# A change to a kernel

A Trainium2 kernel in Tile for eight cores. Each change is traced through the code before it is run; then its result is given, and at the end why.

## The inputs

From the reference program:

~~~python
D_MODEL = 2048
BATCH = 1
SEQ = 256
DEPTH = 2
N_MIXERS = 2
N_CONV_LAYERS = (DEPTH + 1) // 2
N_RWKV_LAYERS = DEPTH // 2
CONV_WIDTH = 3
HEAD_SIZE = 64
N_HEADS = D_MODEL // HEAD_SIZE
D_DECAY_LORA = 96
D_AAA_LORA = 96
D_GATE_LORA = 256
D_FF = 5632
RMS_EPS = 1e-6
GN_EPS = 64e-5
L2_EPS = 1e-12
kernel_name = "hybrid_shortconv_rwkv7_convffn"
_first_inputs = setup_float32
_narrow_inputs = setup_float32
~~~

## The kernel

This version passes the check below. Parts that the changes do not touch are left out, as marked.

~~~python
from concourse import mybir
import concourse.bass as bass
ALU = mybir.AluOpType
AF = mybir.ActivationFunctionType
BF = mybir.dt.bfloat16
F32 = mybir.dt.float32
I32 = mybir.dt.int32
AXX = mybir.AxisListType.X
G = [list(range(8))]
AX = ("core_a", "core_b", "hbm")
D = 2048
KD = 16
# ... lines 13 to 68 left out
class Eng:
    def __init__(self, plan, eng, name, lazy):
        self._p, self._e, self._n, self._lazy = plan, eng, name, lazy
    def __getattr__(self, f):
# ... lines 73 to 75 left out
        def call(*a, **k):
# ... lines 77 to 87 left out
            elif self._n == "DVE":
# ... lines 89 to 99 left out
def kernel(tc, ins, outs):
# ... lines 101 to 103 left out
    V, S, P, T = (Eng(plan, e, n, False) for e, n in engs)
    v, s_, p_, t_ = (Eng(plan, e, n, True) for e, n in engs)
# ... lines 106 to 109 left out
    with ExitStack() as es:
        const = es.enter_context(tc.sbuf_pool(name="const", bufs=1))
        wts = es.enter_context(tc.sbuf_pool(name="wts", bufs=1))
        acts = es.enter_context(tc.sbuf_pool(name="acts", bufs=1))
        ex = es.enter_context(tc.sbuf_pool(name="ex", bufs=2))
        wk = es.enter_context(tc.sbuf_pool(name="wk", bufs=2))
        sm = es.enter_context(tc.sbuf_pool(name="sm", bufs=2))
        dr = es.enter_context(tc.tile_pool(name="dr", bufs=1, space=bass.MemoryType.DRAM))
        pps = es.enter_context(tc.psum_pool(name="pps", bufs=1))
        rings = {}
        def ring(name, dt, n):
            t = pps.tile([128, 512 if dt == F32 else 1024], dt, tag=name, bufs=n, name=name)
# ... lines 122 to 125 left out
            q.append(k)
# ... lines 127 to 129 left out
        def abank(dt=F32, h=0):
            return ring(f"ax_{h}", dt, 1)
        def tbank(dt=F32):
            return ring("tx", dt, 2)
        ident = const.tile([128, 128], BF, name="ident")
        V.memset(ident[:], 1.0)
        P.affine_select(out=ident[:], in_=ident[:], pattern=[[-1, 128]], compare_op=ALU.is_equal, fill=0.0,
                        base=0, channel_multiplier=1)
        slots = {}
        def wtile(shape, dt, tag, name):
            t = wts.tile(shape, dt, tag=tag, name=name)
            k = plan.key(t[:])
            if tag in slots:
                plan.used[k] = plan.last.get(slots[tag], 0.0)
# ... lines 144 to 157 stand in the diff
        V.memset(vr4[:], 0.0)
        chain = []
        def wdma(dst, src, paced=True):
            i = nc.sync.dma_start(out=dst, in_=src)
            n = 2 * free_size(dst) * 128 / 330e3
            k = plan.key(dst)
            plan.dma = max(plan.dma, plan.used.get(k, 0.0)) + n
            plan.ready[k] = ("DMA", plan.dma + 2.0)
            if paced and len(chain) >= 3:
                tc.add_manual_dep(i.ins, chain[-3].name,
                                  mybir.DependencyInfo(mybir.DependencyClass.Sync, mybir.DependencyReason.DATA),
                                  reason="pace")
            chain.append(i.ins)
        def kp(ap):
            return ap.rearrange("(k p) c -> p k c", p=128)
        xpad = dr.tile([8, D], BF, name="xpad")
        zrow = ex.tile([1, D], BF, tag="big", bufs=5, name="zrow")
        V.memset(zrow[:], 0.0)
        vr5 = vrs[:6, 4, :]
        P.dma_start(out=vr5[:], in_=ins["sc_conv"][0].rearrange("t (m c) -> (t m) c", c=128))
        P.dma_start(out=xpad[0:1, :], in_=zrow[:])
        P.dma_start(out=xpad[1:8, :], in_=ins["x"][0, 15:127:16, :])
        for n, nm in enumerate(("rw_w0", "rw_a0", "rw_kk", "rw_ka", "rw_gn_g", "rw_gn_b")):
            P.dma_start(out=vr3[6 + 2 * n:8 + 2 * n, :], in_=ins[nm].rearrange("a (m c) -> (a m) c", c=128))
        P.dma_start(out=vr3[18:20, :], in_=ins["rw_rk"][0].rearrange("(m q) c -> m (q c)", q=2))
        vr2 = vrs[:96, 1, :]
        for g, (j0, n) in enumerate(((1, 1), (4, 2), (2, 1), (0, 1), (3, 1))):
            r0 = (0, 1, 3, 4, 5)[g] * 16
            P.dma_start(out=vr2[r0:r0 + 16 * n, :], in_=ins["rw_mu"][0, j0:j0 + n].rearrange("j (k c) -> (j k) c", c=128))
        Win = wtile([128, KD, 768], BF, "wA", "Win")
        for j in (1, 2, 0):
            for kh in range(2):
                wdma(Win[:, 8 * kh:8 * kh + 8, 256 * j:256 * j + 256],
                     kp(ins["sc_w_in"][0, 1024 * kh:1024 * kh + 1024, bass.ds(pid * 256 + 2048 * j, 256)]), False)
        Wout = wtile([128, 2, D], BF, "wo", "wout")
        wdma(Wout[:], kp(ins["sc_w_out"][0]), False)
        x17s = []
        for h in range(2):
            x17 = ex.tile([32, D], BF, tag="big", bufs=5, name="x17")
            x17s.append(x17)
            if h == 0:
                nc.sync.dma_start(out=x17[0:1, :], in_=xpad[bass.ds(pid, 1), :])
                nc.sync.dma_start(out=x17[1:17, :], in_=ins["x"][0, bass.ds(pid * 16, 16), :])
            else:
                nc.sync.dma_start(out=x17[0:17, :], in_=ins["x"][0, bass.ds(pid * 16 + 127, 17), :])
        fc = ins["ffn_conv"].rearrange("l t c -> (l t) c")
        fb = ins["ffn_conv_b"]
        small = []
        for gu in range(2):
            b0 = 48 * gu
            o = pid * FL + 5632 * gu
            for dst, src in ((vr4[b0:b0 + 30, :], fc[:, bass.ds(o, 640)].rearrange("a (m c) -> a m c", c=128)),
                             (vr4[30:36, 64 * gu:64 * gu + 64], fc[:, bass.ds(o + 640, 64)]),
                             (vr4[b0 + 36:b0 + 46, :], fb[:, bass.ds(o, 640)].rearrange("a (m c) -> a m c", c=128)),
                             (vr4[46:48, 64 * gu:64 * gu + 64], fb[:, bass.ds(o + 640, 64)])):
                small.append(lambda dst=dst, src=src: nc.sync.dma_start(out=dst, in_=src))
# ... lines 214 to 227 left out
            w = wtile([128, 6, D], BF, "wD", name)
# ... lines 229 to 254 left out
        P.affine_select(out=nup[:], in_=nup[:], pattern=[[1, 128]], compare_op=ALU.is_gt, fill=0.0,
                        base=0, channel_multiplier=-1)
        nlo = const.tile([128, 128], BF, name="nlo")
        P.memset(nlo[:], -1.0)
        P.affine_select(out=nlo[:], in_=nlo[:], pattern=[[-1, 128]], compare_op=ALU.is_gt, fill=0.0,
                        base=0, channel_multiplier=1)
        iup = const.tile([128, 128], BF, name="iup")
        P.memset(iup[:], 1.0)
        P.affine_select(out=iup[:], in_=iup[:], pattern=[[1, 128]], compare_op=ALU.is_ge, fill=0.0,
                        base=0, channel_multiplier=-1)
        m_dT = const.tile([128, 128], BF, name="m_dT")
        P.tensor_tensor(out=m_dT[:], in0=nup[:], in1=b8[:], op=ALU.mult)
        m_d = const.tile([128, 128], BF, name="m_d")
        P.tensor_tensor(out=m_d[:], in0=nlo[:], in1=b8[:], op=ALU.mult)
        m_l3 = const.tile([128, 128], BF, name="m_l3")
        P.tensor_tensor(out=m_l3[:], in0=nlo[:], in1=b32[:], op=ALU.mult)
        m_l2 = const.tile([128, 128], BF, name="m_l2")
        P.tensor_tensor(out=m_l2[:], in0=m_l3[:], in1=m_d[:], op=ALU.subtract)
        P.tensor_tensor(out=m_l3[:], in0=nlo[:], in1=m_l3[:], op=ALU.subtract)
        P.tensor_scalar(out=cenm[:], in0=b64[:], scalar1=-1.0 / 64, scalar2=None, op0=ALU.mult)
        P.tensor_tensor(out=cenm[:], in0=ident[:], in1=cenm[:], op=ALU.add)
        hind = const.tile([128, 2], BF, name="hind")
        V.tensor_copy(hind[:], b64[:, 0:128:64])
        def bc4(m):
            return m[:].unsqueeze(1).to_broadcast([128, 4, 128])
        def vec_T(rows, n, name):
            ps = abank(BF)
            T.transpose(ps[:, :n], rows[:n, :], ident[:n, :n])
            t = const.tile([128, n], F32, name=name)
            V.tensor_copy(t[:], ps[:, :n])
            return t
        RS = 0.375
        def rsqrt_g(src, pp, n, eps, op=ALU.add, pre=None, out=None):
            x = src
            if pre is not None or eps is not None:
                xt_ = sm.tile([128, n], F32, name="nx")
                x = xt_[:pp]
                if pre is not None:
                    yield v.tensor_scalar(out=x, in0=src, scalar1=pre, scalar2=eps, op0=ALU.mult, op1=op)
                else:
                    yield v.tensor_scalar(out=x, in0=src, scalar1=eps, scalar2=None, op0=op)
            y = sm.tile([128, n], F32, name="ny")
            yield v.tensor_scalar(out=y[:pp].bitcast(I32), in0=x.bitcast(I32), scalar1=-0.5, scalar2=float(0x5f3759df),
                                  op0=ALU.mult, op1=ALU.add)
            a = sm.tile([128, n], F32, name="na")
# ... lines 300 to 302 left out
            c = sm.tile([128, n], F32, name="nb")
            yield v.scalar_tensor_tensor(out=c[:pp], in0=b[:pp], scalar=-10.0 / 3, in1=b[:pp], op0=ALU.add, op1=ALU.mult)
            if out is not None:
                dst, view = out
                yield v.scalar_tensor_tensor(out=dst, in0=view(c[:pp]), scalar=5.0, in1=view(y[:pp]), op0=ALU.add, op1=ALU.mult)
                return dst
            y2 = sm.tile([128, n], F32, name="ny2")
            yield v.scalar_tensor_tensor(out=y2[:pp], in0=c[:pp], scalar=5.0, in1=y[:pp], op0=ALU.add, op1=ALU.mult)
            return y2
        def now(g):
            try:
                while True:
                    next(g).emit()
            except StopIteration as e:
# ... lines 317 to 360 stand in the diff
            return W["fv"][:, c:c + 1]
        def fbias(l, gu, i):
# ... lines 363 to 381 stand in the diff
        def after(h, g):
            later(2 + h, g)
        def sider(h):
            while True:
                yield lambda: bool(side[h])
                yield from side[h].pop(0)
                done[h] += 1
        def settled(h, left=0):
            return lambda: added[h] - done[h] <= left
        def coll(h, sends):
            with tc.collective(replica_groups=G, shared_outs=[d[:] for d, _, _, _ in sends], sems=len(sends),
                               stream=f"s{h}") as cc:
                for (d, s, kind, pat), sem in zip(sends, cc.sems):
                    inc = cc.remote_dma_broadcast_einops(d[:], s[:], remote_sem=sem, **{kind: pat})
                    cc.wait_inc(sem, inc, acquire=[d[:]])
                    t = max(plan.ready.get(plan.key(s[:]), (0, 0.0))[1], plan.xch) + 0.5
                    plan.xch = t + free_size(d[:]) * 2 * 128 * 8 / 8 / 350e3
                    if plan.dma > t:
                        plan.xch += 1.8
# ... lines 401 to 410 stand in the diff
            src = ex.tile([128, 8, KD, w], BF, name="a2s")
            def evac(mp, pv):
                a = pv.ap
                win = bass.AP(pv.tensor, pv.offset, [a[0], a[1], (16, 8), (1, w)])
                dst = src[:, :, 2 * mp:2 * mp + 2, :].rearrange("p s m t -> p m s t")
                if mp % 2:
                    yield s_.copy(dst, win)
                else:
                    yield v.tensor_copy(dst, win)
            for mp in range(8):
                yield settled(h, 1)
                ps = bank(h)
                pv = ps[:, :2 * n].rearrange("p (m t) -> p m t", t=n)
                for j in range(2):
                    m = 2 * mp + j
                    for k in range(nk):
                        yield t_.matmul(pv[:, j, :], lhsT=lhs(k, m), rhs=rhs(k), start=(k == 0), stop=(k == nk - 1))
                later(h, evac(mp, pv))
            yield settled(h)
            plan.bulk[h] = False
            rcv = ex.tile([128, 8, KD * w], BF, tag="big", bufs=5, name="a2r")
            coll(h, [(rcv, src[:].rearrange("p s m t -> p s (m t)"), "rearrange", "R p S f -> S p R f")])
            if hook:
                hook()
            ps = abank(h=h)
            for r in range(8):
                yield t_.matmul(ps[:, :KD * w], lhsT=ident[:], rhs=rcv[:, r, :], start=(r == 0), stop=(r == 7))
            return ps[:, :KD * w].rearrange("p (k t) -> p k t", t=w), w
        def stat(h, hp, w):
            sq = wk.tile([128, KD, 17], BF, name=f"sq{h}", bufs=1)
            yield s_.activation(out=sq[:, :, :w], in_=hp, func=AF.Square)
            st = abank(h=h)
            for k in range(KD):
                yield t_.matmul(st[:, :w], lhsT=ones_m[:], rhs=sq[:, k, :w], start=(k == 0), stop=False)
            yield t_.matmul(st[:, :w], lhsT=ones_m[:], rhs=epst[:, :w], start=False, stop=True)
            return (yield from rsqrt_g(st[:, :w], 128, w, None))
        def kb(g, w):
            return g.unsqueeze(2).to_broadcast([128, KD, w])
        def tb(g, w):
            return g.unsqueeze(1).to_broadcast([128, KD, w])
        def post(h, hp, w, g1, g2):
            xr = xres[h][:, :, 17 - w:17]
            hg = wk.tile([128, KD, 17], F32, tag="f1k", bufs=4, name="hg")[:, :, :w]
            yield v.tensor_tensor(out=hg, in0=hp, in1=kb(g1, w), op=ALU.mult)
            r1 = yield from stat(h, hp, w)
            yield v.tensor_tensor(out=hg, in0=hg, in1=tb(r1[:, :w], w), op=ALU.mult)
            yield v.tensor_tensor(out=xr, in0=xr, in1=hg, op=ALU.add)
            if g2 is None:
                return None
            xg = wk.tile([128, KD, 17], F32, tag="f1k", bufs=4, name="xg")[:, :, :w]
            yield v.tensor_tensor(out=xg, in0=xr, in1=kb(g2, w), op=ALU.mult)
            r2 = yield from stat(h, xr, w)
            ln = ex.tile([128, KD, 17], BF, name="ln")[:, :, :w]
            yield v.tensor_tensor(out=ln, in0=xg, in1=tb(r2[:, :w], w), op=ALU.mult)
            return ln
        def gather(h, ln, w):
            s = ex.tile([128, KD, 16], BF, name="ags")
            yield v.tensor_copy(s[:], ln[:, :, w - 16:w])
            d = ex.tile([128, 8, KD, 16], BF, tag="big", bufs=5, name="agd")
            coll(h, [(d[:].rearrange("p r k t -> p r (k t)"), s[:].rearrange("p k t -> p (k t)"), "repeat", "R p f -> S p R f")])
            return d
        ch = acts.tile([128, 2, 258], BF, tag="hp0", name="ch")
        V.memset(ch[:, :, 0:2], 0.0)
        gb = acts.tile([128, 2, 258], BF, tag="hp1", name="gb")
        V.memset(gb[:, :, 0:1], 0.0)
        def mixer0(h):
            t0 = 128 * h
            hold = {}
# ... lines 479 to 503 stand in the diff
                for m in range(2):
                    c = 256 * j + 128 * m
                    for k in range(KD):
# ... lines 507 to 516 stand in the diff
                z = wk.tile([128, 2, 130], BF, name="z", bufs=3)
                zz = z[:, :ng_]
                yield s_.copy(zz[:, :, 2:130], pv[:, :ng_])
                yield p_.tensor_copy(zz[:, :, 0:2], zc[:, i, :ng_])
                yield p_.tensor_copy(zc[:, i, :ng_], zz[:, :, 128:130])
                u = []
                for gu in range(ng_):
                    t1 = wk.tile([128, 128], F32, tag="u", bufs=6, name=f"u{gu}")
                    yield s_.activation(out=t1[:], in_=pv[:, gu, :], func=AF.Identity, bias=fbias(l, gu, i), scale=fcol(l, gu, 2, i))
                    u.append(t1)
                after(h, arith(i, z, u, ng_))
            def arith(i, z, u, ng_):
                for tap in (1, 0):
                    for gu in range(ng_):
                        t1 = u[gu]
                        yield v.scalar_tensor_tensor(out=t1[:], in0=z[:, gu, tap:128 + tap], scalar=fcol(l, gu, tap, i),
                                                     in1=t1[:], op0=ALU.mult, op1=ALU.add)
                p = 128
                if i == 5:
                    p = 64
                    u1 = wk.tile([128, 128], F32, tag="u", bufs=6, name="u1")
                    yield s_.copy(u1[:64], u[0][64:128])
                    u.append(u1)
                th = wk.tile([128, 128], F32, tag="u", bufs=6, name="th")
                yield s_.activation(out=th[:p], in_=u[0][:p], func=AF.Tanh, scale=0.5)
                yield v.scalar_tensor_tensor(out=th[:p], in0=th[:p], scalar=1.0, in1=u[0][:p], op0=ALU.add, op1=ALU.mult)
                yield v.tensor_tensor(out=act[:p, i, ao + t0:ao + 128 + t0], in0=th[:p], in1=u[1][:p], op=ALU.mult)
            plan.bulk[h] = True
            for i in range(6):
                if i == 3:
                    mid()
                yield settled(h, 1)
                yield settled(2 + h, 1)
                ps = bank(h)
                pv = ps[:, :256].rearrange("p (m t) -> p m t", t=128)
                ng_ = 2 if i < 5 else 1
                for gu in range(ng_):
                    c = (FL + 64) * gu + 128 * i
                    for k in range(KD):
                        yield t_.matmul(pv[:, gu, :], lhsT=Wup[:, k, c:c + 128], rhs=xT[:, :, k, :],
                                        start=(k == 0), stop=(k == KD - 1))
                later(h, evac(i, pv, ng_))
# ... lines 559 to 566 stand in the diff
                return act[:, k, t0:t0 + 129] if halo else act[:, k, t0 + 2:t0 + 130]
            return (yield from out_proj(h, lhs, rhs, 6, halo))
        def zbuf():
            zc = acts.tile([128, 6, 2, 2], BF, name="zc")
            V.memset(zc[:], 0.0)
            a = acts.tile([128, 6, 260], BF, name="act")
            V.memset(a[:, :, 0:1], 0.0)
            V.memset(a[64:128, 5, :], 0.0)
            return zc, a
        def mixes(h, ln):
            xx = ex.tile([128, 256], BF, tag="mix", bufs=2, name="xx")
            x3 = xx[:].rearrange("p (k t) -> p k t", t=16)
            yield v.tensor_tensor(out=x3, in0=ln[:, :, 0:16], in1=ln[:, :, 1:17], op=ALU.subtract)
            def mix(j):
                o = ex.tile([128, KD, 16], BF, tag="mix1", bufs=6, name=f"mix{j}")
                m = W["mu"][:, j // 3, KD * (j % 3):KD * (j % 3) + KD]
                yield v.tensor_tensor(out=o[:], in0=x3, in1=m.unsqueeze(2).to_broadcast([128, KD, 16]), op=ALU.mult)
                yield v.tensor_tensor(out=o[:], in0=o[:], in1=ln[:, :, 1:17], op=ALU.add)
                return o
            res = {}
            def send(nm, o):
                f = 64 if nm == "hd" else 256
                d = ex.tile([128, 8, f // 16, 16], BF, tag=("hd" if nm == "hd" else "big"), bufs=(2 if nm == "hd" else 5), name=nm)
                coll(h, [(d[:].rearrange("p r k t -> p r (k t)"), o[:].rearrange("p k t -> p (k t)"), "repeat", "R p f -> S p R f")])
                res[nm] = d
            send("kd", (yield from mix(3)))
            ps = abank(h=h)
            hs = ex.tile([128, 4, 16], BF, name="hs")
            pv = ps[:, :64].rearrange("p (j t) -> p j t", t=16)
            yield v.memset(hs[96:128, 0:2, :], 0.0)
            for a, (c0, n0) in enumerate(((0, 96), (96, 96), (192, 256))):
                src = yield from mix(a)
                for j in range(max(1, n0 // 128)):
                    c, n = c0 + 128 * j, min(n0, 128)
                    for k in range(KD):
                        yield t_.matmul(pv[:n, a + j, :], lhsT=W["W1"][:, k, c:c + n], rhs=src[:, k, :], start=(k == 0), stop=(k == KD - 1))
            mr = yield from mix(4)
            yield s_.activation(out=hs[:96, 0, :], in_=pv[:96, 0, :], func=AF.Tanh)
            yield s_.copy(hs[:96, 1, :], pv[:96, 1, :])
            gt = wk.tile([128, 2, 16], F32, name="gt")
            yield s_.activation(out=gt[:], in_=pv[:, 2:4, :], func=AF.Tanh, scale=0.5)
            yield v.tensor_scalar(out=hs[:, 2:4, :], in0=gt[:], scalar1=0.5, scalar2=0.5, op0=ALU.mult, op1=ALU.add)
            send("hd", hs)
            send("rd", mr)
            send("vd", (yield from mix(5)))
            return [res[n] for n in ("hd", "kd", "rd", "vd")]
        st8 = {}
        hpad = []
        def make_hpad():
            for h in range(2):
                hpad.append([])
                for n, nm in enumerate(("atp", "rtp")):
                    t = acts.tile([128, 2, 2, 128], BF, tag=f"hp{2 * h + n}", name=f"{nm}{h}")
                    for e in range(2):
                        P.memset(t[64 - 64 * e:128 - 64 * e, e], 0.0)
                    hpad[h].append(t)
        def rwkv(h, hd, kd, rd, vd):
# ... lines 624 to 630 left out
            def lora2(parts):
                ps = bank(h)
                pv = ps[:, :256].rearrange("p (m t) -> p m t", t=128)
                for m in range(2):
                    for n, (w, p, j) in enumerate(parts):
                        yield t_.matmul(pv[:, m, :], lhsT=w[:p, 128 * m:128 * m + 128], rhs=hd[:p, :, j, :], start=(n == 0), stop=(n == len(parts) - 1))
                return pv
            def t2(name, dt=BF, n=128):
                if dt == F32:
                    return wk.tile([128, 2, n], dt, tag="f1k", bufs=4, name=name)
                return wk.tile([128, 2, n], dt, name=name, bufs=(2 if name in ("bt", "kt", "gs", "bv", "vT") else 1))
            kps = yield from proj(W["krv"][:, 0], kd)
            ku, sq, kr = t2("ku"), t2("ksq"), t2("kr")
            for m in range(2):
                yield s_.activation(out=sq[:, m, :], in_=kps[:, m, :], func=AF.Square, scale=cv[:, 10 + m:11 + m])
            yield v.tensor_copy(kr[:], kps)
            for m in range(2):
                yield v.tensor_scalar(out=ku[:, m, :], in0=kr[:, m, :], scalar1=cv[:, 24 + m:25 + m], scalar2=None, op0=ALU.mult)
            sps = abank(h=h)
            for m in range(2):
                yield t_.matmul(sps[:, 2 * m:2 * m + 2], lhsT=sq[:, m, :], rhs=hind[:], start=True, stop=True)
            rb = wk.tile([128, 4, 64], BF, name="rb", bufs=1)
            yield from rsqrt_g(sps[:, 0:4], 128, 4, 1e-24, op=ALU.max, out=(rb[:], lambda z: z.unsqueeze(2).to_broadcast([128, 4, 64])))
            nps = abank(h=h)
            npv = nps[:, :256].rearrange("p (m t) -> p m t", t=128)
            for m in range(2):
                yield t_.matmul(npv[:, m, :], lhsT=rb[:, 2 * m:2 * m + 2, :].rearrange("p a b -> p (a b)"), rhs=ident[:], start=True, stop=True)
# ... lines 658 to 661 left out
            for m in range(2):
                yield s_.activation(out=tw[:, m, :], in_=wps[:, m, :], func=AF.Tanh, bias=cvh[:, 0 + m:1 + m], scale=0.5)
            ld = t2("ld", F32)
            yield v.tensor_scalar(out=ld[:], in0=tw[:], scalar1=0.5 * DEC, scalar2=0.5 * DEC, op0=ALU.mult, op1=ALU.add)
            cl = t2("cl", F32, 129)
            yield v.memset(cl[:, :, 0:1], 0.0)
            for m in range(2):
                yield v.tensor_tensor_scan(out=cl[:, m, 1:129], data0=onesf[:].to_broadcast([128, 128]), data1=ld[:, m, :], initial=0.0, op0=ALU.mult, op1=ALU.add)
            ncm = sm.tile([128, 2], F32, name="ncm")
            yield v.tensor_scalar(out=ncm[:].unsqueeze(2), in0=cl[:, :, 64:65], scalar1=-1.0, scalar2=None, op0=ALU.mult)
            ep, en = t2(f"ep{h}", BF, 129), t2("en", BF, 129)
            for m in range(2):
                yield s_.activation(out=ep[:, m, :], in_=cl[:, m, :], func=AF.Exp, bias=ncm[:, m:m + 1])
                yield s_.activation(out=en[:, m, :], in_=cl[:, m, :], func=AF.Exp, bias=cl[:, m, 64:65], scale=-1.0)
            aps = yield from lora2([(W2a, 96, 1)])
            ta = t2("ta", F32)
            for m in range(2):
                yield s_.activation(out=ta[:, m, :], in_=aps[:, m, :], func=AF.Tanh, bias=cvh[:, 2 + m:3 + m], scale=0.5)
            av = t2("av")
            yield v.tensor_scalar(out=av[:], in0=ta[:], scalar1=0.5, scalar2=0.5, op0=ALU.mult, op1=ALU.add)
            kf = t2("kf")
            for m in range(2):
                yield v.tensor_scalar(out=kf[:, m, :], in0=ta[:, m, :], scalar1=cvh[:, 6 + m:7 + m], scalar2=ka1[:, m:m + 1], op0=ALU.mult, op1=ALU.add)
            gps = yield from lora2([(W2g[:, 0, :], 128, 2), (W2g[:, 1, :], 128, 3)])
            gs = t2("gs")
            later(h, iter([s_.copy(gs[:], gps)]))
            yield settled(h)
            k2 = t2("k2")
# ... lines 690 to 695 stand in the diff
            atp, rtp = hpad[h]
            for e in range(2):
                b = 64 * e
                yield v.tensor_tensor(out=atp[b:b + 64, e], in0=kn[b:b + 64], in1=ep[b:b + 64, :, 0:128], op=ALU.mult)
            ba = t2("ba")
            yield v.tensor_tensor(out=ba[:], in0=kn[:], in1=av[:], op=ALU.mult)
            yield v.tensor_tensor(out=bt[:], in0=ba[:], in1=en[:, :, 1:129], op=ALU.mult)
            yield v.tensor_tensor(out=kt[:], in0=k2[:], in1=en[:, :, 1:129], op=ALU.mult)
# ... lines 704 to 707 left out
            for m in range(2):
                yield v.scalar_tensor_tensor(out=rk[:, m, :], in0=rps[:, m, :], scalar=cv[:, 18 + m:19 + m], in1=k2[:, m, :], op0=ALU.mult, op1=ALU.mult)
            def heads(lhs, pad, aside=False):
                ps = abank(h=h) if aside else tbank()
                pv = ps[:].rearrange("p (q t) -> p q t", t=128)
                for m in range(2):
                    yield t_.matmul(pv[:, 2 * m:2 * m + 2, :], lhsT=lhs[:, m, :], rhs=pad[:, :, m, :], start=True, stop=True)
                return pv
            def heads_t(pad, rhs):
                ps = tbank()
                pv = ps[:].rearrange("p (q t) -> p q t", t=128)
                for q in range(4):
                    yield t_.matmul(pv[:, q, :], lhsT=pad[:, q % 2, q // 2, :], rhs=rhs[:, q // 2, :], start=True, stop=True)
# ... lines 721 to 725 left out
            def late_mask(lhs, pad, m, name):
                pv = yield from heads(lhs, pad, True)
                t = t4(name)
                yield s_.copy(t[:], pv)
                yield p_.tensor_tensor(out=t[:], in0=t[:], in1=bc4(m), op=ALU.mult)
            if h == 1:
                yield lambda: "yA" in ev_
# ... lines 733 to 736 left out
            yield s_.copy(L3[:], p2)
# ... lines 738 to 741 left out
            yield v.tensor_tensor(out=i1[:], in0=DT[:], in1=bc4(ident), op=ALU.add)
# ... lines 743 to 746 left out
            def ev(name, *terms):
                t = t4(name)
                turn[0] += 1
                for g in range(2):
                    ps = bank(h) if turn[0] % 2 else tbank()
# ... lines 752 to 798 left out
            def mmv(terms):
                ps = abank(h=h)
# ... lines 801 to 832 left out
            if h == 0:
# ... lines 834 to 838 left out
                yield s_.copy(bk[:].rearrange("p a m c -> p (a m c)"), pst[:, :512])
                sp_ = bank(h)
                spv = sp_[:, :256].rearrange("p (m e c) -> p m e c", m=2, e=2)
                for m in range(2):
                    yield t_.matmul(spv[:, m], lhsT=bk[:, 0, m, :], rhs=U[:, 2 * m:2 * m + 2, :], start=True, stop=False)
                    yield t_.matmul(spv[:, m], lhsT=bk[:, 1, m, :], rhs=vt[:, 2 * m:2 * m + 2, :], start=False, stop=True)
                ssb = wk.tile([128, 2, 64], F32, name="ssb", bufs=1)
                for e in range(2):
                    yield v.tensor_copy(ssb[64 * e:64 * e + 64], spv[64 * e:64 * e + 64, :, e, :])
                st8["S"] = (ssb, ep)
                ev_.add("S")
            ysq = wk.tile([128, 4, 64], F32, tag="f1k", bufs=4, name="ysq")
            yield s_.activation(out=ysq[:], in_=yp, func=AF.Square, scale=0.125)
            s2 = sm.tile([128, 4], F32, name="s2")
            yield v.tensor_reduce(out=s2[:], in_=ysq[:], axis=AXX, op=ALU.add)
            yr = yield from rsqrt_g(s2[:], 128, 4, 64e-5)
            yn = wk.tile([128, 4, 64], BF, name="yn", bufs=1)
            yield v.tensor_tensor(out=yn[:], in0=yp, in1=yr[:, :4].unsqueeze(2).to_broadcast([128, 4, 64]), op=ALU.mult)
            pst = abank(BF, h)
            for m in range(2):
                yield t_.transpose(pst[:, 128 * m:128 * m + 128], yn[:, 2 * m:2 * m + 2, :].rearrange("p a c -> p (a c)"), ident[:])
            gy = t2("gy")
            yo = t2("yo", F32)
            for m in range(2):
                yield v.scalar_tensor_tensor(out=yo[:, m, :], in0=pst[:, 128 * m:128 * m + 128], scalar=cv[:, 14 + m:15 + m], in1=bv[:, m, :],
                                       op0=ALU.mult, op1=ALU.add)
            yield v.tensor_tensor(out=gy[:], in0=yo[:], in1=gs[:], op=ALU.mult)
            return (yield from out_proj(h, lambda k, m: W["Wo"][:, k, 128 * m:128 * m + 128], lambda k: gy[:, k, :], 2, False))
        ev_ = set()
        W = {}
        def load_l0():
            W["Wd0"] = load_down(0, "wD")
            w1 = wtile([128, KD, 448], BF, "w1", "W1")
            wdma(w1[:, :, 0:96], kp(ins["rw_w1"][0]))
            wdma(w1[:, :, 96:192], kp(ins["rw_a1"][0]))
            wdma(w1[:, :, 192:448], kp(ins["rw_g1"][0]))
            W["W1"] = w1
            wdma(W2w[:], ins["rw_w2"][0])
            wdma(W2a[:], ins["rw_a2"][0])
            wdma(W2g[:], kp(ins["rw_g2"][0]))
            wkrv = wtile([128, 3, KD, 256], BF, "wA", "wkrv")
            for j, nm in enumerate(("rw_wk", "rw_wr", "rw_wv")):
                for q in range(2):
                    wdma(wkrv[:, j, 8 * q:8 * q + 8, :], kp(ins[nm][0, 1024 * q:1024 * q + 1024, :]))
            W["krv"] = wkrv
            load_wo()
            W["z0"] = zbuf()
            make_hpad()
            ev_.add("l0")
        def get_mid(l, w):
            if ("mid", l) not in W:
                W["mid", l] = mid_up(w)
            return W["mid", l]
        def load_wo():
            wo = wtile([128, 2, D], BF, "wo", "wo")
# ... lines 894 to 901 stand in the diff
            ev_.add("wo")
        W2w = wts.tile([96, 256], BF, name="w2w")
        W2a = wts.tile([96, 256], BF, name="w2a")
        W2g = wts.tile([128, 2, 256], BF, name="w2g")
        onesf = const.tile([128, 1], F32, name="onesf")
        V.memset(onesf[:], 1.0)
        rkt = [acts.tile([128, 4, 128], BF, name=f"rkt{i}") for i in range(10)]
        def half(h):
            hp, w = yield from mixer0(h)
            ln = yield from post(h, hp, w, gvec(0, 1), gvec(0, 2))
            ev_.add(("mx", h))
            xT = yield from gather(h, ln, 17)
            yield "l0"
            if h == 1:
                yield "up00"
# ... lines 917 to 925 stand in the diff
            hp, w = yield from rwkv(h, *m)
            ln = yield from post(h, hp, w, gvec(1, 1), gvec(1, 2))
            xT = yield from gather(h, ln, 16)
            yield "wo"
            if h == 1:
                yield "up10"
# ... lines 932 to 937 stand in the diff
            if h == 1:
                yield "outA"
            if h == 0:
                W["ot"] = ex.tile([128, 1024], BF, tag="a2s", name="ot")
                W["od"] = wtile([128, 8, 1024], BF, "wA", "od")
            od, ot = W["od"], W["ot"]
            s = ex.tile([128, KD, 16], BF, name="ags")
            yield v.tensor_copy(s[:], xres[h][:, :, 1:17])
            sends = []
            for q in range(2):
                p0 = 32 * (2 * h + q)
                ps = abank(BF, h)
                for k in range(8):
                    yield t_.transpose(ps[:16, 128 * k:128 * k + 128], s[:, 8 * q + k, :], ident[:])
                yield (v.tensor_copy if q else s_.copy)(ot[p0:p0 + 16], ps[:16, :])
                sends.append((od[p0:p0 + 16], ot[p0:p0 + 16], "repeat", "R p f -> S p R f"))
# ... lines 954 to 957 left out
            ev_.add("out" + "AB"[h])
        def merge(gens):
            st = [[g, None, h] for h, g in gens]
            def step(x):
                try:
                    x[1] = next(x[0])
                except StopIteration:
                    x[1] = None
            for x in st:
                step(x)
            while True:
# ... lines 969 to 975 stand in the diff
                    elif callable(o):
                        if not o():
                            continue
                        t = -1.0
                    elif o is None:
                        continue
                    else:
                        t = plan.start(o) + (0.1 if plan.bulk[x[2]] else 0.0)
                    if best is None or t < best[0]:
                        best = (t, x)
                if best is None:
                    break
                x = best[1]
                if isinstance(x[1], Op):
                    x[1].emit()
# ... lines 991 to 994 stand in the diff
~~~

## The check

Each version is built for the chip and then run in the instruction-level simulator with its race detector on. The run must end, and the outputs must be finite and agree with the reference within bounds. A version can fail by a data race, a semaphore race, a deadlock, NaN or inf, wrong values, a read of memory that it has not written, or a refusal by the build. The simulator fills memory that was never written with NaN and refuses most reads of bytes that still belong to an earlier tile. Tile gives a tile its slot at its first write; tiles of one tag take their slots in the order in which the code first writes them, while other ready work may be reordered; a deadlock over slots is found when the kernel is built.

## Change 1, to the kernel above

~~~diff
--- before.py
+++ after.py
@@ -144,14 +144,14 @@
             slots[tag] = k
             return t
         early = wtile([128, 6, D], BF, "wD", "early")
+        vrs = ex.tile([128, 6, 128], BF, tag="big", bufs=5, name="vrs")
+        vr1 = vrs[:128, 0, :]
+        nc.sync.dma_start(out=vr1[:], in_=ins["norm_g"].rearrange("l j (k c) -> (l j k) c", c=128))
         xtok = []
         for h in range(2):
             t = early[:, 2 + h, :]
             nc.sync.dma_start(out=t, in_=ins["x"][0, 128 * h:128 * h + 128, :])
             xtok.append(t)
-        vrs = ex.tile([128, 6, 128], BF, tag="big", bufs=5, name="vrs")
-        vr1 = vrs[:128, 0, :]
-        P.dma_start(out=vr1[:], in_=ins["norm_g"].rearrange("l j (k c) -> (l j k) c", c=128))
         vr3 = vrs[:32, 2, :]
         V.memset(vr3[:], 0.0)
         vr4 = vrs[:128, 3, :]
@@ -317,44 +317,61 @@
                 return e.value
         def rsqrt(*a, **k):
             return now(rsqrt_g(*a, **k))
-        ng = vec_T(vr1, 128, "ng")
-        V.tensor_scalar(out=ng[:], in0=ng[:], scalar1=RS, scalar2=None, op0=ALU.mult)
+        ng = const.tile([128, 128], F32, name="ng")
+        ngp = abank(BF)
+        T.transpose(ngp[:, :128], vr1, ident[:])
+        V.tensor_scalar(out=ng[:], in0=ngp[:, :128], scalar1=RS, scalar2=None, op0=ALU.mult)
         def gvec(l, j):
             return ng[:, (l * 4 + j) * 16:(l * 4 + j) * 16 + 16]
-        xT0 = []
+        xT0, rB = [], []
         for h in range(2):
-            junk = early[:, 4 + h, :]
-            ss = sm.tile([128, 1], F32, name="ss0")
-            S.activation(out=junk, in_=xtok[h], func=AF.Square, accum_out=ss[:])
-            r = rsqrt(ss[:], 128, 1, 1e-6, pre=1.0 / D)
-            xn = junk
-            V.tensor_scalar(out=xn, in0=xtok[h], scalar1=r[:], scalar2=None, op0=ALU.mult)
             xt = early[:, h, :].rearrange("p (k t) -> p k t", t=128)
             for q in range(2):
                 ps = bank(q, BF)
                 pv = ps[:].rearrange("p (k t) -> p k t", t=128)
                 for k in range(8):
-                    T.transpose(pv[:, k, :], xn[:, (8 * q + k) * 128:(8 * q + k + 1) * 128], ident[:])
-                V.tensor_tensor(out=xt[:, 8 * q:8 * q + 8, :], in0=pv,
-                                in1=gvec(0, 0)[:, 8 * q:8 * q + 8].unsqueeze(2).to_broadcast([128, 8, 128]),
-                                op=ALU.mult)
+                    T.transpose(pv[:, k, :], xtok[h][:, (8 * q + k) * 128:(8 * q + k + 1) * 128], ident[:])
+                if q == 0 or h == 1:
+                    V.tensor_tensor(out=xt[:, 8 * q:8 * q + 8, :], in0=pv,
+                                    in1=gvec(0, 0)[:, 8 * q:8 * q + 8].unsqueeze(2).to_broadcast([128, 8, 128]),
+                                    op=ALU.mult)
+                else:
+                    for k in range(8):
+                        S.activation(out=xt[:, 8 * q + k, :], in_=pv[:, k, :], func=AF.Copy, scale=gvec(0, 0)[:, 8 * q + k:8 * q + k + 1])
             xT0.append(xt)
+        onesq = ex.tile([128, 128], F32, tag="mix1", bufs=6, name="onesq")
+        V.memset(onesq[:], 1.0)
+        for h in range(2):
+            ss = sm.tile([128, 1], F32, name="ss0")
+            S.activation(out=early[:, 4 + h, :], in_=xtok[h], func=AF.Square, accum_out=ss[:])
+            r = rsqrt(ss[:], 128, 1, 1e-6, pre=1.0 / D)
+            dg = ex.tile([128, 128], F32, tag="mix1", bufs=6, name="dg")
+            V.tensor_scalar(out=dg[:], in0=ident[:], scalar1=r[:], scalar2=None, op0=ALU.mult)
+            ps = abank(h=h)
+            T.matmul(ps[:, :128], lhsT=onesq[:], rhs=dg[:], start=True, stop=True)
+            rb_ = [ex.tile([128, 128], F32, tag="mix1", bufs=6, name=f"rB{n}") for n in range(2)]
+            S.copy(rb_[0][:], ps[:, :128])
+            S.activation(out=rb_[1][:], in_=ps[:, :128], func=AF.Square)
+            rB.append(rb_)
         cv = const.tile([128, 32], F32, name="cv")
         cvh = const.tile([128, 8], F32, name="cvh")
         ka1 = const.tile([128, 2], F32, name="ka1")
         def make_cv():
-            ps = abank(BF)
-            T.transpose(ps[:, :32], vr3[:], ident[:32, :32])
-            V.tensor_copy(cv[:], ps[:, :32])
-            V.tensor_scalar(out=cv[:, 24:26], in0=cv[:, 10:12], scalar1=RS, scalar2=None, op0=ALU.mult)
-            V.tensor_scalar(out=cv[:, 14:16], in0=cv[:, 14:16], scalar1=RS, scalar2=None, op0=ALU.mult)
-            V.tensor_scalar(out=cvh[:], in0=cv[:, 6:14], scalar1=0.5, scalar2=None, op0=ALU.mult)
-            V.tensor_scalar(out=ka1[:], in0=cvh[:, 6:8], scalar1=-1.0, scalar2=1.0, op0=ALU.mult, op1=ALU.add)
+            ps = tbank(BF)
+            yield t_.transpose(ps[:, :32], vr3[:], ident[:32, :32])
+            yield v.tensor_copy(cv[:], ps[:, :32])
+            yield v.tensor_scalar(out=cv[:, 24:26], in0=cv[:, 10:12], scalar1=RS, scalar2=None, op0=ALU.mult)
+            yield v.tensor_scalar(out=cv[:, 14:16], in0=cv[:, 14:16], scalar1=RS, scalar2=None, op0=ALU.mult)
+            yield v.tensor_scalar(out=cvh[:], in0=cv[:, 6:14], scalar1=0.5, scalar2=None, op0=ALU.mult)
+            yield v.tensor_scalar(out=ka1[:], in0=cvh[:, 6:8], scalar1=-1.0, scalar2=1.0, op0=ALU.mult, op1=ALU.add)
         def make_fv():
-            fv = vec_T(vr4, 96, "fv")
-            V.tensor_scalar(out=fv[:, 48:96], in0=fv[:, 48:96], scalar1=0.5, scalar2=None, op0=ALU.mult)
+            ps = tbank(BF)
+            yield t_.transpose(ps[:, :96], vr4[:96, :], ident[:96, :96])
+            fv = const.tile([128, 96], F32, name="fv")
+            yield v.tensor_copy(fv[:], ps[:, :96])
+            yield v.tensor_scalar(out=fv[:, 48:96], in0=fv[:, 48:96], scalar1=0.5, scalar2=None, op0=ALU.mult)
             for c0, cn in ((30, 6), (46, 2)):
-                V.tensor_scalar(out=fv[64:128, c0:c0 + cn], in0=fv[64:128, c0:c0 + cn], scalar1=0.5, scalar2=None, op0=ALU.mult)
+                yield v.tensor_scalar(out=fv[64:128, c0:c0 + cn], in0=fv[64:128, c0:c0 + cn], scalar1=0.5, scalar2=None, op0=ALU.mult)
             W["fv"] = fv
         def fcol(l, gu, tap, i):
             c = 48 * gu + ((l * 3 + tap) * 5 + i if i < 5 else 30 + l * 3 + tap)
@@ -363,19 +380,17 @@
             c = 48 * gu + (36 + l * 5 + i if i < 5 else 46 + l)
             return W["fv"][:, c:c + 1]
         Wup0 = load_up(0)
-        xres = []
+        xres = [acts.tile([128, KD, 17], F32, name=f"xres{h}") for h in range(2)]
         def make_xres():
             for h in range(2):
                 x17 = x17s[h]
-                ps = abank(BF)
+                ps = tbank(BF)
                 pv = ps[:, :288].rearrange("p (k t) -> p k t", t=18)
                 for k in range(KD):
-                    T.transpose(pv[:, k, 0:17], x17[:17, 128 * k:128 * k + 128], ident[:17, :17])
-                xr = acts.tile([128, KD, 17], F32, name=f"xres{h}")
-                V.tensor_copy(xr[:], pv[:, :, 0:17])
-                xres.append(xr)
-        side = [[], [], [], []]
-        added, done = [0] * 4, [0] * 4
+                    yield t_.transpose(pv[:, k, 0:17], x17[:17, 128 * k:128 * k + 128], ident[:17, :17])
+                yield v.tensor_copy(xres[h][:], pv[:, :, 0:17])
+        side = [[], [], [], [], []]
+        added, done = [0] * 5, [0] * 5
         def later(h, g):
             side[h].append(g)
             added[h] += 1
@@ -401,10 +416,10 @@
                         plan.dma += 1.5
                     plan.ready[plan.key(d[:])] = ("X", plan.xch + 0.6)
         def make_mu():
-            ps = abank(BF)
-            T.transpose(ps[:, :96], vr2[:], ident[:96, :96])
+            ps = tbank(BF)
+            yield t_.transpose(ps[:, :96], vr2[:], ident[:96, :96])
             mu = const.tile([128, 2, 48], BF, name="mu")
-            V.tensor_copy(mu[:].rearrange("p a b -> p (a b)"), ps[:, :96])
+            yield v.tensor_copy(mu[:].rearrange("p a b -> p (a b)"), ps[:, :96])
             W["mu"] = mu
         def out_proj(h, lhs, rhs, nk, halo, hook=None, lat=4.0):
             n, w = (129, 17) if halo else (128, 16)
@@ -479,25 +494,31 @@
             def evac(j, pv):
                 if j == 1:
                     cs = hold["c"] = wk.tile([128, 2, 128], F32, tag="f1k", bufs=4, name="cs")
-                    yield s_.copy(cs[:], pv)
+                    yield v.tensor_tensor(out=cs[:], in0=pv, in1=rB[h][1][:].unsqueeze(1).to_broadcast([128, 2, 128]), op=ALU.mult)
                     return
                 if j == 2:
                     yield v.tensor_tensor(out=ch[:, :, 2 + t0:130 + t0], in0=pv, in1=hold["c"][:], op=ALU.mult)
                     if h == 0:
                         W["c0"] = vec_T(vr5, 6, "c0")
                     c0 = W["c0"]
+                    t1 = hold["t"] = wk.tile([128, 2, 128], F32, tag="f1k", bufs=4, name="ct")
                     for m in range(2):
-                        t1 = hold[m] = wk.tile([128, 128], F32, tag="u", bufs=6, name="ct")
-                        yield v.tensor_scalar(out=t1[:], in0=ch[:, m, 2 + t0:130 + t0], scalar1=c0[:, 4 + m:5 + m], scalar2=None, op0=ALU.mult)
+                        yield s_.activation(out=t1[:, m], in_=ch[:, m, 2 + t0:130 + t0], func=AF.Copy, scale=c0[:, 4 + m:5 + m])
                     for tap in (1, 0):
                         for m in range(2):
-                            t1 = hold[m]
-                            yield v.scalar_tensor_tensor(out=t1[:], in0=ch[:, m, tap + t0:128 + tap + t0], scalar=c0[:, 2 * tap + m:2 * tap + m + 1],
-                                                         in1=t1[:], op0=ALU.mult, op1=ALU.add)
+                            yield v.scalar_tensor_tensor(out=t1[:, m], in0=ch[:, m, tap + t0:128 + tap + t0], scalar=c0[:, 2 * tap + m:2 * tap + m + 1],
+                                                         in1=t1[:, m], op0=ALU.mult, op1=ALU.add)
+                    yield v.tensor_tensor(out=t1[:], in0=t1[:], in1=rB[h][0][:].unsqueeze(1).to_broadcast([128, 2, 128]), op=ALU.mult)
                     return
-                for m in range(2):
-                    yield v.tensor_tensor(out=gb[:, m, 1 + t0:129 + t0], in0=pv[:, m, :], in1=hold[m][:], op=ALU.mult)
+                yield v.tensor_tensor(out=gb[:, :, 1 + t0:129 + t0], in0=pv, in1=hold["t"][:], op=ALU.mult)
             for j in (1, 2, 0):
+                if h == 1:
+                    yield ("in", 0, j)
+                elif j != 1:
+                    yield ("in", 1, 1 if j == 2 else 2)
+                else:
+                    for g_ in (make_xres, make_fv, make_cv, make_mu):
+                        later(4, g_())
                 yield settled(h, 1)
                 ps = bank(h)
                 pv = ps[:, :256].rearrange("p (m t) -> p m t", t=128)
@@ -507,10 +528,11 @@
                         yield t_.matmul(pv[:, m, :], lhsT=Win[:, k, c:c + 128], rhs=xT0[h][:, k, :],
                                         start=(k == 0), stop=(k == KD - 1))
                 later(h, evac(j, pv))
+                ev_.add(("in", h, j))
             yield settled(h)
             return (yield from out_proj(h, lambda k, m: Wout[:, k, 128 * m:128 * m + 128], lambda k: gb[:, k, t0:t0 + 129], 2, True,
-                                        (lambda: (make_cv(), make_fv(), make_mu(), make_xres())) if h == 0 else load_l0))
-        def ffn(l, h, Wup, mid, Wd, xT, zc, act, halo, after_up=None):
+                                        None))
+        def ffn(l, h, Wup, mid, Wd, xT, zc, act, halo):
             t0 = 128 * h
             ao = 1 if halo else 2
             def evac(i, pv, ng_):
@@ -559,8 +581,6 @@
             ev_.add(f"up{l}{h}")
             yield settled(h)
             yield settled(2 + h)
-            if after_up:
-                after_up()
             def lhs(k, m):
                 return Wd[:, k, 128 * m:128 * m + 128]
             def rhs(k):
@@ -690,6 +710,7 @@
             yield v.tensor_tensor(out=k2[:], in0=kr[:], in1=kf[:], op=ALU.mult)
             rps = yield from proj(W["krv"][:, 1], rd)
             vps = yield from proj(W["krv"][:, 2], vd)
+            ev_.add(("vd", h))
             vT = t2("vT")
             yield s_.copy(vT[:], vps)
             bt, kt = t2("bt"), t2("kt")
@@ -894,8 +915,15 @@
             for q in range(2):
                 wdma(wo[:, q, :], ins["rw_wo"][0, 128 * q:128 * q + 128, :])
             W["Wo"] = wo
-        def load_l1():
+        def loads():
+            yield ("mx", 0)
+            yield ("mx", 1)
+            load_l0()
+            yield "up01"
+            yield ("vd", 0)
             W["up1"] = load_up(1)
+            yield "ffn0B"
+            load_d1()
         def load_d1():
             W["Wd1"] = load_down(1, "wD")
             W["z1"] = zbuf()
@@ -917,9 +945,7 @@
                 yield settled(0)
                 yield settled(2)
             z0, a0 = W["z0"]
-            hp, w = yield from ffn(0, h, Wup0, lambda: get_mid(0, Wup0), W["Wd0"], xT, z0, a0, True, load_l1 if h == 1 else None)
-            if h == 1:
-                load_d1()
+            hp, w = yield from ffn(0, h, Wup0, lambda: get_mid(0, Wup0), W["Wd0"], xT, z0, a0, True)
             ev_.add("ffn0" + "AB"[h])
             ln = yield from post(h, hp, w, gvec(0, 3), gvec(1, 0))
             m = yield from mixes(h, ln)
@@ -932,6 +958,7 @@
                 yield settled(0)
                 yield settled(2)
             z1, a1 = W["z1"]
+            yield "ffn0B"
             hp, w = yield from ffn(1, h, W["up1"], lambda: get_mid(1, W["up1"]), W["Wd1"], xT, z1, a1, False)
             ev_.add("ffn1" + "AB"[h])
             yield from post(h, hp, w, gvec(1, 3), None)
@@ -969,7 +996,7 @@
                 best = None
                 for x in st:
                     o = x[1]
-                    if isinstance(o, str):
+                    if isinstance(o, (str, tuple)):
                         if o not in ev_:
                             continue
                         t = -1.0
@@ -991,4 +1018,4 @@
                 step(x)
             assert st[0][1] is None and st[3][1] is None, [x[1] for x in st]
         with tc.manual_schedule(engines={ET.PE, ET.Activation, ET.DVE, ET.SP}):
-            merge([(0, half(0)), (0, sider(0)), (0, sider(2)), (1, half(1)), (1, sider(1)), (1, sider(3))])
+            merge([(0, half(0)), (0, sider(0)), (0, sider(2)), (1, half(1)), (1, sider(1)), (1, sider(3)), (0, sider(4)), (1, loads())])
~~~

### Trace

1. The diff, hunk by hunk.
 - `vrs` (tag `big`, 5 buffers) is made earlier, and `vr1` loads on `nc.sync` instead of `P`.
 - `ng` is transposed and scaled in one step. `xT0` now holds raw x times gain. `onesq`, `dg` and `rB` are new in tag `mix1`, with one fp32 matmul per half.
 - `make_cv`, `make_fv`, `make_xres` and `make_mu` become generators on `tbank`, queued on a new `side[4]`.
 - mixer0 scales by `rB`, keeps `ct` in `f1k`, and takes turns through `("in", h, j)` events.
 - The hooks go; a `loads()` generator replaces them, gated by `("mx",h)`, `"up01"`, `("vd",0)` and `"ffn0B"`.
 - `merge` accepts tuples and gains `sider(4)` and `loads()`.

2. `vr1` on SP. The access is row 0 of `vrs`; `vr3` and `vr4` are rows 2 and 3, so the memsets do not overlap it. The Trainium skill's DMA page says a cast needs the GpSimd path. Does `norm_g` need one? `vr4` already receives `ffn_conv` through `nc.sync` into the same BF tile, so parameters of that kind need none; the dtype of `norm_g` itself is not printed. A small residue stays open.

3. The algebra. `rsqrt_g` ends in (b - 10/3)*b + 5, which is 8/3 of the usual cubic correction, and `ng` carries RS = 0.375 = 3/8. The product of r and `ng` is therefore unscaled. Each of the three projections carries one gain and lacks one r. `cs` is multiplied by `rB[h][1]` = r², so `ch` has both its factors before the taps mix tokens. `ct` is multiplied by `rB[h][0]` = r after the taps, for the gate's own token. All three factors are supplied at the right token index.

4. `rB` itself. The matmul gives out[p,t] = sum over k of ones[k,p]*diag(r)[k,t] = r[t] on every partition. Shape [128,128] fp32 is 512 B, inside one bank. Its operands are fp32; the language allows that, since the matmul loads such weights itself. GpSimd touches none of this PSUM.

5. Tag `mix1`, 6 slots. First writes: onesq, dg, rB0, rB1, dg, rB0, rB1, seven tiles. The seventh comes after the first `dg` was read by the h=0 matmul and after its own half's matmul. No later instruction is needed to free that slot. A `mixes` tile is 16*16*2 = 512 B, so the slot size stays.

6. Could `Copy` with a pointer scale be refused? The Trainium skill on ScalarE gives scale as an immediate or a `[128,1]` pointer; `gvec` slices and `c0` columns are fp32 [128,1]. The bias is left at its default. Legal as printed.

7. Event order in mixer0. h0 j=1 does not wait; h1 j=1 waits for (in,0,1); h0 j=2 for (in,1,1); h1 j=2 for (in,0,2); h0 j=0 for (in,1,2); h1 j=0 for (in,0,0). Each event is added after matmuls that wait only on an earlier one, so there is no cycle. `merge` accepts tuples.

8. `W["c0"]` is made in h0's `evac(2)`, but (in,0,2) is added when that evac is only queued. Can h1's `evac(2)` read it first? It is queued after 32 more matmuls. h0's product on DVE can start no later by the plan, and on a tie `t < best[0]` keeps `sider(0)`, listed ahead of `sider(1)`. After that product the resume runs `vec_T` at once. The same ordering covers `ch` columns 128 and 129 and `gb` column 128, which h1 reads from h0. This is the plan's ordering, not an event, but it holds for equal chains where h0 leads.

9. `f1k`, 4 slots: cs0, cs1, ct0, ct1, in some interleaving. The next is `hg`, after `out_proj`; both `cs` tiles have been read by then. `hold["t"]` is set by evac(2) and read by evac(0) of the same FIFO.

10. Nothing waits on `settled(4)`. Could `post` read `xres` before `make_xres` emits? It is queued first on `side[4]`, at h0's j=1, before any mixer matmul. `post` needs six projection blocks, `out_proj`, and a collective that the plan charges to `plan.xch`. While half 0 waits on weights or the exchange, a `side[4]` transpose has the earlier start and is chosen. So `xres`, then `fv`, `cv`, `mu`, are emitted well before `post`, `fcol` and `mixes`. The margin rests on times, but is many operations wide.

11. Tag `big`: vrs, zrow, x17, x17, rcv of h0 fill five. The second rcv can use zrow's slot, read by the xpad DMA. `agd` can follow rcv, read by the identity matmuls. No write needs a reader emitted after it. `tbank` has two slots, and each generator on `side[4]` reads its bank before the next begins. The other printed `tbank` users are in rwkv.

12. `loads()`. Both `("mx",h)` are added before `gather`, and half yields `"l0"` after that, so `load_l0` runs. `make_hpad` reuses `hp0` and `hp1` after both mixers are done. `("vd",0)` comes inside `rwkv(0)`, which waits for nothing from later loads. `z1, a1 = W["z1"]` stands before the new `yield "ffn0B"`: a KeyError? By the line numbers, `ev_.add("wo")` closes `load_d1`, after `W["z1"] = zbuf()`, and half yields `"wo"` first. `W["up1"]` is set earlier in the same generator. The assert still names indices 0 and 3, the two halves.

13. Weighing. No fault survives. The riskiest new access is `post` reading `xres` without an event, closed by `later(4, g_())` before the first matmul and by `merge` choosing the earliest start. The open residues are the `norm_g` dtype and planner timing. The forecast is a pass.

Verdict before the run: it passes the check (chance of passing: 77 in 100).

### Result

The version passed the check.

## Why change 1 passed

A near version deadlocked:

~~~text
concourse.bass_interp.DeadlockException: Deadlock detected!
Tile atp0_925 (needed by I-926, InstMemset from kernel.py::60) is waiting for a slot of tag 'hp0' of pool 'acts' (bufs=1); all of that tag's slots are held by ch_326.
Tile rtp0_928 (needed by I-929, InstMemset from kernel.py::60) is waiting for a slot of tag 'hp1' of pool 'acts' (bufs=1); all of that tag's slots are held by gb_328.
Tile ax_0_478 (needed by I-479, InstMatmult from kernel.py::60) is waiting for a slot of tag 'ax_0' (without tag= or offset=, a tile's tag is its name) of pool 'pps' (bufs=1); all of that tag's slots are held by ax_0_366.
[cut]
~~~

From that version to this one:

~~~diff
--- before.py
+++ after.py
@@ -358,5 +358,5 @@
         ka1 = const.tile([128, 2], F32, name="ka1")
         def make_cv():
-            ps = abank(BF)
+            ps = tbank(BF)
             yield t_.transpose(ps[:, :32], vr3[:], ident[:32, :32])
             yield v.tensor_copy(cv[:], ps[:, :32])
@@ -366,5 +366,5 @@
             yield v.tensor_scalar(out=ka1[:], in0=cvh[:, 6:8], scalar1=-1.0, scalar2=1.0, op0=ALU.mult, op1=ALU.add)
         def make_fv():
-            ps = abank(BF)
+            ps = tbank(BF)
             yield t_.transpose(ps[:, :96], vr4[:96, :], ident[:96, :96])
             fv = const.tile([128, 96], F32, name="fv")
@@ -385,5 +385,5 @@
             for h in range(2):
                 x17 = x17s[h]
-                ps = abank(BF)
+                ps = tbank(BF)
                 pv = ps[:, :288].rearrange("p (k t) -> p k t", t=18)
                 for k in range(KD):
@@ -417,5 +417,5 @@
                     plan.ready[plan.key(d[:])] = ("X", plan.xch + 0.6)
         def make_mu():
-            ps = abank(BF)
+            ps = tbank(BF)
             yield t_.transpose(ps[:, :96], vr2[:], ident[:96, :96])
             mu = const.tile([128, 2, 48], BF, name="mu")
~~~

The place most likely to break is the turning of `make_cv`, `make_fv`, `make_xres` and `make_mu` from calls that run whole into generators. `merge` emits them one operation at a time, between operations of the mixers. Each holds a PSUM bank from its first transpose to its last `tensor_copy`.

In the near version they took `abank(BF)`, which is tag `ax_0` with one buffer. The printed mixer code takes that tag as well: `W["c0"] = vec_T(vr5, 6, "c0")` inside `evac`, then the sum bank in `out_proj` and `stat`. If such a tile is first written between a generator's first write and its last read, the single slot must be freed by an instruction emitted later on an engine whose order `manual_schedule` fixes.

That is what the message shows: `ax_0_478`, needed by a matmul, waits while `ax_0_366` holds the tag. `ch_326` and `gb_328` then keep `hp0` and `hp1`, likely because the mixer stands still behind it. The message does not name the two users that met; since the repair moves only the four generators, at least one of them was such a generator.

Here `ps = tbank(BF)` moves all four to `tx`, with two buffers. `sider(4)` runs them one after another, and the other printed users of `tx` are in `rwkv`, far later. The rule comes from the message and the code.

On a chip. No chip run of this version is shown, and a pass in the simulator leaves that open.

The trace in hindsight. The forecast was right. Step 11 decided it: each generator reads its bank before the next begins, and the other printed `tbank` users are in `rwkv`. It did not name `ax_0`, the one-buffer tag that `vec_T`, `out_proj` and `stat` still take, so the real risk was closed without being stated.

Step 3 holds: (b - 10/3)*b + 5 is 8/3 of (15 - 10b + 3b*b)/8, the correction for an inverse square root that converges cubically, although it is quadratic in b. At b = 1 its value is 8/3, and the product with 0.375 is 1.

Step 10 miscounts in "six projection blocks": the `post` of half 0 needs five, because the sixth, j=0 of half 1, itself waits for `("in", 0, 0)` and nothing in half 0 waits for it before `post`. The margin stays many operations wide.

Steps 8 and 10 rested on planner times, with the lines of the plan and of `Op` left out; the pass settles them for this build, and the `norm_g` doubt of step 2.

To carry over. When helpers that ran whole become generators interleaved by a merge under a fixed engine order, list every other user of each one-buffer PSUM tag they hold and check that none can first write it between the helper's first write and last read.
